# A change to a kernel

A Trainium2 kernel in Tile. Each change is traced through the code before it is run; then its result is given, and at the end why.

## The inputs

From the reference program:

~~~python
D_MODEL = 1024
BATCH = 1
SEQ = 256
DEPTH = 1
CHUNK = 64
Q_BLOCK = 128
EPS = 1e-6
ROPE_THETA = 10000.0
DA_HEADS = 4
DA_HEAD_DIM = 64
DA_V_DIM = 2 * DA_HEAD_DIM
DA_QK_WIDTH = DA_HEADS * 2 * DA_HEAD_DIM
DA_WIDTH = DA_HEADS * DA_V_DIM
HG_HEADS = 4
HG_KEY_DIM = 128
HG_V_DIM = 128
HG_WIDTH = HG_HEADS * HG_KEY_DIM
N_BRANCHES = 2
IN_SPLITS = [DA_QK_WIDTH, DA_QK_WIDTH, DA_WIDTH,
             HG_WIDTH, HG_WIDTH, HG_HEADS * HG_V_DIM, HG_HEADS * HG_V_DIM,
             D_MODEL, D_MODEL]
IN_COLS = sum(IN_SPLITS)
N_EXPERTS = 32
TOP_K = 4
D_EXPERT = D_MODEL
SWIGLU_LIMIT = 7.0
SWIGLU_ALPHA = 1.702
MOE_BLOCK = 256
kernel_name = "hybrid_diffattn_hgrn2_moe_block"
_drawn_inputs = setup_inputs
def setup_inputs(seed: int = 0) -> dict:
    key = jax.random.key(seed)
    ks = jax.random.split(key, 32)
    nrm = lambda k, shape, s: jax.random.normal(k, shape, jnp.float32) * s
    gain = lambda k, shape: 1.0 + 0.05 * jax.random.normal(k, shape, jnp.float32)
    L, D, E = DEPTH, D_MODEL, N_EXPERTS
    return {
        "x": nrm(ks[0], (BATCH, SEQ, D), 1.0),
        "c": nrm(ks[1], (BATCH, D), 1.0),
        "w_mod": nrm(ks[2], (L, D, 6 * D), 0.5 * D ** -0.5),
        "b_mod": nrm(ks[3], (L, 6 * D), 0.02),
        "norm_pre_mix": gain(ks[4], (L, D)),
        "norm_post_mix": gain(ks[5], (L, D)),
        "w_in": nrm(ks[6], (L, D, IN_COLS), D ** -0.5),
        "da_lambda_q1": nrm(ks[7], (L, DA_HEAD_DIM), 0.1),
        "da_lambda_k1": nrm(ks[8], (L, DA_HEAD_DIM), 0.1),
        "da_lambda_q2": nrm(ks[9], (L, DA_HEAD_DIM), 0.1),
        "da_lambda_k2": nrm(ks[10], (L, DA_HEAD_DIM), 0.1),
        "da_subln": gain(ks[11], (L, DA_V_DIM)),
        "hg_lb_logits": nrm(ks[12], (L + 1, HG_WIDTH), 0.1),
        "hg_norm": gain(ks[13], (L, HG_V_DIM)),
        "w_branch_a": nrm(ks[14], (L, DA_WIDTH, D), DA_WIDTH ** -0.5),
        "w_branch_b": nrm(ks[15], (L, HG_HEADS * HG_V_DIM, D), (HG_HEADS * HG_V_DIM) ** -0.5),
        "w_out": nrm(ks[16], (L, D, D), D ** -0.5),
        "norm_pre_ffn": gain(ks[17], (L, D)),
        "norm_post_ffn": gain(ks[18], (L, D)),
        "router_w": nrm(ks[19], (L, D, E), D ** -0.5),
        "router_b": nrm(ks[20], (L, E), 0.01),
        "w_gate_up": nrm(ks[21], (L, E, D, 2 * D_EXPERT), D ** -0.5),
        "b_gate_up": nrm(ks[22], (L, E, 2 * D_EXPERT), 0.02),
        "w_down": nrm(ks[23], (L, E, D_EXPERT, D), D_EXPERT ** -0.5),
        "b_down": nrm(ks[24], (L, E, D), 0.02),
    }
def setup_inputs(seed=0):
    import zlib
    import numpy as np
    out = dict(_drawn_inputs(seed))
    spreads = {}
    factors = {'da_lambda_q1': 2.699,
     'da_lambda_k1': 3.796,
     'da_lambda_q2': 8.0,
     'da_lambda_k2': 7.882,
     'hg_lb_logits': 5.893,
     'norm_post_ffn': 3.997,
     'router_b': 3.634,
     'b_gate_up': 8.0,
     'b_down': 8.0}
    for name, (base, spread) in spreads.items():
        noise = np.random.default_rng([zlib.crc32(name.encode()), seed]).standard_normal(out[name].shape)
        drawn = base * np.exp(spread * noise) if base else spread * noise
        out[name] = __import__('jax').numpy.asarray(drawn.astype(out[name].dtype))
    for name, factor in factors.items():
        out[name] = (out[name] * factor).astype(out[name].dtype)
    return out
~~~

## The kernel

This version passes the check below. Parts that the changes do not touch are left out, as marked.

~~~python
import math
from collections import deque
from contextlib import ExitStack, nullcontext
import numpy as np
import concourse.bass as bass
import concourse.tile as tile
from concourse import mybir
from concourse.masks import make_identity
from concourse._compat import with_exitstack
F32 = mybir.dt.float32
F32R = mybir.dt.float32r
BF16 = mybir.dt.bfloat16
I32 = mybir.dt.int32
AF = mybir.ActivationFunctionType
ALU = mybir.AluOpType
AX = mybir.AxisListType
ET = mybir.EngineType
PSUM = bass.MemoryType.PSUM
P = 128
D = 1024
S = 256
KD = D // P
NT = S // P
NE = 32
TOPK = 4
DFF = 1024
H = 4
EPS = 1e-6
LIMIT = 7.0
# ... lines 30 to 40 stand in the diff
LASTS = 27
NEG = float(np.finfo(np.float32).min)
@with_exitstack
def kernel_body(ctx, tc, a, out):
    nc = tc.nc
    const = ctx.enter_context(tc.tile_pool(name="const", bufs=1, side="left"))
    arena = ctx.enter_context(tc.tile_pool(name="arena", bufs=1, side="left"))
    small = ctx.enter_context(tc.tile_pool(name="small", bufs=4, side="left"))
    lctx = ExitStack()
    late = lctx.enter_context(tc.tile_pool(name="late", bufs=1, side="right"))
    psa = ctx.enter_context(tc.tile_pool(name="psa", bufs=4, space=PSUM))
    psb = ctx.enter_context(tc.tile_pool(name="psb", bufs=2, space=PSUM))
    psc = ctx.enter_context(tc.tile_pool(name="psc", bufs=2, space=PSUM))
    def bank(pool, *shape):
        t = pool.tile([P, 512], F32, name="bank")
        if not shape:
            return t
        if len(shape) == 2:
            return t[:, : shape[0] * shape[1]].rearrange("p (a b) -> p a b", b=shape[1])
        return t[:, : shape[0]]
    piece = lambda i, dt=F32: (arena if i < NA else mo).tile([P, 2048], dt, name="piece", tag=f"ar{i}", bufs=1)
    held = {}
    def ar(i):
        if i not in held:
            held[i] = piece(i)
        return held[i]
    slots = deque()
    def use(*pieces):
        slots.clear()
        slots.extend(pieces)
    def chunk(src, *shape):
        v = part(spot(), 0, *shape)
        nc.sync.dma_start(v, src)
        return v
    def spot():
        slots.rotate(-1)
        return piece(slots[-1])
    def part(t, off, *shape):
        t = ar(t) if isinstance(t, int) else t
        v = t[:, off : off + int(np.prod(shape))]
        if len(shape) == 2:
            return v.rearrange("p (a b) -> p a b", b=shape[1])
        if len(shape) == 3:
            return v.rearrange("p (a b c) -> p a b c", b=shape[1], c=shape[2])
        return v
# ... lines 86 to 92 left out
    def split(v, n, m, order=False):
        hi = late.tile([P, 2048], F32R, name="hi", bufs=3).rearrange("p (a b) -> p a b", b=m)
        (seq if order else now)(A, lambda: nc.scalar.copy(hi, v))
# ... lines 96 to 99 left out
    def split_between(v, m, before):
        hi = late.tile([P, 2048], F32R, name="hi", bufs=3).rearrange("p (a b) -> p a b", b=m)
        lo = piece(parts[0], F32R).rearrange("p (a b) -> p a b", b=m)
        parts.rotate(-1)
        for i in range(2):
            before(i)
            h = slice(2 * i, 2 * i + 2)
            seq(A, lambda: nc.scalar.copy(hi[:, h], v[:, h]))
            seq(V, lambda: nc.vector.tensor_tensor(lo[:, h], v[:, h], hi[:, h].bitcast(F32), ALU.subtract))
        return hi, lo
    def mm3(out, lhs, rhs, start, stop):
        (ah, al), (bh, bl) = lhs, rhs
        nc.tensor.matmul(out, ah, bh, start=start, stop=False, skip_group_check=True)
        nc.tensor.matmul(out, ah, bl, start=False, stop=False, skip_group_check=True)
        return nc.tensor.matmul(out, al, bh, start=False, stop=stop, skip_group_check=True)
    rows = lambda ap, r0, n: ap[r0 : r0 + n * P, :].rearrange("(k p) n -> p k n", p=P)
    as_rows = lambda ap: ap.rearrange("(r q) -> r q", q=P)
    one_row = lambda ap: ap.rearrange("(o q) -> o q", o=1)
    x = const.tile([P, NT, D], F32, name="x")
# ... lines 119 to 124 left out
    vec_rows += [(8 * i, 8 * i + 8, n) for i, n in enumerate(("norm_pre_mix", "norm_pre_ffn", "norm_post_mix", "norm_post_ffn"))]
    def mod_loads(h, between=()):
        ws, between = [], list(between)
        for i in range(KD // 2):
            w = part(piece(slots.popleft()), 0, 2, 2, 512)
            for m in range(2):
                nc.sync.dma_start(w[:, m], rows(a["w_mod"], 2 * P * i, 2)[:, :, 512 * (2 * m + h) : 512 * (2 * m + h + 1)])
# ... lines 132 to 138 left out
    ident = const.tile([P, P], F32, name="ident")
    make_identity(nc, ident)
# ... lines 141 to 145 left out
    nc.gpsimd.affine_select(out=lower, in_=ones, pattern=[[1, P]], compare_op=ALU.is_gt, fill=0.0,
                            base=0, channel_multiplier=-1)
    iota = const.tile([P, S + CA], F32, name="iota")
    nc.gpsimd.iota(iota, pattern=[[1, S + CA]], base=1, channel_multiplier=0, allow_small_or_imprecise_dtypes=True)
    xn2 = const.tile([P, NT, D], F32, name="xn2")
    acc = const.tile([P, NT, D], F32, name="acc")
    gw2 = const.tile([P, KD], F32, name="gw2")
    s2 = late.tile([P, D], F32, name="s2")
    bgu = const.tile([96, 2 * DFF], BF16, name="bgu")
    sel = const.tile([96, NE], BF16, name="sel")
# ... lines 156 to 159 left out
    posm = const.tile([P, NT, NE], F32, name="posm")
    gates = const.tile([P, NT, NE], F32, name="gates")
    counts = const.tile([1, NE + 1], I32, name="counts")
    homes = {"s0": (0, 0), "s1": (0, 1024), "s3": (1, 0), "s7": (1, 1024), "s4": (7, 0), "s8": (7, 1024),
             "s2": (s2, 0), "sx0": (xn2[:, 0], 0), "sx1": (xn2[:, 1], 0), "s5": (acc[:, 0], 0), "s6": (acc[:, 1], 0)}
    home = lambda n, *shape: part(*homes[n], *shape)
    t4 = lambda n: home(n, H, S)
    turn = {}
    def rot(n, *shape):
        t, off, size, bufs = {"t0": (4, 0, 512, 2), "t1": (4, 1024, 512, 2), "t2": (5, 0, 512, 2), "at": (5, 1024, 256, 2)}[n]
        turn[n] = (turn.get(n, -1) + 1) % bufs
        return part(t, off + size * turn[n], *shape)
    def rstd_of(ss, n, dim):
        v = small.tile([P, 8], F32, name="rs_v")[:, :n]
        r = small.tile([P, 8], F32, name="rs_r")[:, :n]
        nc.vector.tensor_scalar(v, ss, 1.0 / dim, EPS, ALU.mult, ALU.add)
        nc.gpsimd.tensor_tensor(r, v, mhalf[:, :n], ALU.pow)
        return r
    def square_mean(junk, v, ms):
        return nc.scalar.activation(junk, v, AF.Square, scale=D**-0.5, accum_out=ms)
    def rstd_of_halves(ms, order=False):
        v = small.tile([P, 1], F32, name="rh_v")
        r = small.tile([P, 1], F32, name="rh_r")
        (seq if order else now)(V, lambda: nc.vector.scalar_tensor_tensor(v, ms[:, 0:1], EPS, ms[:, 1:2], ALU.add, ALU.add))
        nc.gpsimd.tensor_tensor(r, v, mhalf[:, 0:1], ALU.pow)
        return r
    pt = bank(psb, KD)
    nc.tensor.transpose(pt, crow, ident[0:KD, 0:KD])
    csil = late.tile([P, KD], F32, name="csil")
    first = nc.scalar.activation(csil, pt, AF.Sigmoid)
    nc.vector.tensor_tensor(csil, pt, csil, ALU.mult)
    csx = late.tile([P, KD, 32], F32, name="csx")
    nc.vector.tensor_copy(csx, csil.unsqueeze(2).to_broadcast([P, KD, 32]))
    ssx = late.tile([P, NT], F32, name="ssx")
    with tc.issue_after(first.ins):
        for t in range(NT):
            nc.scalar.activation(part(2, t * D, D), x[:, t], AF.Square, accum_out=ssx[:, t : t + 1])
    rx = rstd_of(ssx, NT, D)
# ... lines 198 to 200 left out
    def mod_part(pm, i, w):
        for j in range(4):
            last = nc.tensor.matmul(pm[32 * j : 32 * j + 32], csx[:, 2 * i + j % 2], w[:, j // 2, j % 2], start=i == 0, stop=i == KD // 2 - 1)
        return last
    def mod_half(h, pm):
        m = late.tile([P, 512], F32, name="modrow")
        seq(A, lambda: nc.scalar.copy(m, pm))
        ptm = bank(psb, 4, P)
        for i in range(4):
            seq(T, lambda: nc.tensor.transpose(ptm[:, i], m[:, i * P : (i + 1) * P], ident))
        src = ptm.rearrange("p i (m k r) -> p k m i r", m=2, k=2)[..., 0]
        of_half = lambda v: v.rearrange("p (m k) -> p m k", m=2)[:, :, 4 * h : 4 * h + 4]
        seq(V, lambda: nc.vector.tensor_tensor(of_half(modc[:, 0:16]), src[:, 0], of_half(b_sh1_sc1), ALU.add))
        seq(V, lambda: nc.vector.tensor_tensor(of_half(modc[:, 0:16]), of_half(modc[:, 0:16]), src[:, 1], ALU.add))
        ks = slice(4 * h, 4 * h + 4)
        seq(V, lambda: nc.vector.scalar_tensor_tensor(sa1[:, ks], sc1[:, ks], 1.0, npm[:, ks], ALU.add, ALU.mult))
    def transposed_cols(src, kp, pool):
        ph = bank(pool, 2, S)
        for k in range(2):
            for t in range(NT):
                nc.tensor.transpose(ph[:, k, t * P : (t + 1) * P], src[:, t, (2 * kp + k) * P : (2 * kp + k + 1) * P], ident)
        return ph
    hTh, hTl = (part(piece(i, F32R), 0, KD, S) for i in (14, 15))
    def normed(kp, ph, engine):
        f = late.tile([P, 512], F32, name="f", bufs=2).rearrange("p (k s) -> p k s", k=2)
        for i in range(2):
            ki = slice(2 * kp + i, 2 * kp + i + 1)
            if engine is A:
                seq(A, lambda: nc.scalar.activation(f[:, i], ph[:, i], AF.Identity, bias=sh1[:, ki], scale=sa1[:, ki]))
            else:
                seq(V, lambda: nc.vector.tensor_scalar(f[:, i], ph[:, i], sa1[:, ki], sh1[:, ki], ALU.mult, ALU.add))
        return f
    def normed_split(kp, f):
        ks = slice(2 * kp, 2 * kp + 2)
        seq(A, lambda: nc.scalar.copy(hTh[:, ks], f))
        seq(V, lambda: nc.vector.tensor_tensor(hTl[:, ks], f, hTh[:, ks].bitcast(F32), ALU.subtract))
    def win_chunk(i, kh):
        return chunk(rows(a["w_in"], 512 * kh, 4)[:, :, 512 * i : 512 * (i + 1)], 4, 512)
# ... lines 239 to 242 left out
    def proj(w):
        pp = [bank(psa) for t in range(NT)]
        for kh, (wh, wl) in enumerate(w):
            for t in range(NT):
                ts = slice(t * P, (t + 1) * P)
                for k in range(4):
                    K = 4 * kh + k
                    mm3(pp[t], (hTh[:, K, ts], hTl[:, K, ts]), (wh[:, k], wl[:, k]), K == 0, K == KD - 1)
        return pp
    def proj_T(pp, kh, w, hs=range(H), ks=range(4)):
        wh, wl = w
        for h in hs:
            hs = slice(h * P, (h + 1) * P)
            for k in ks:
                K = 4 * kh + k
                last = mm3(pp[h // 2][:, h % 2], (wh[:, k, hs], wl[:, k, hs]), (hTh[:, K], hTl[:, K]), K == 0 and h % 2 == 0, K == KD - 1)
        return last
    pm = bank(psb)
    for i, w in enumerate(mods[:3]):
        seq(T, lambda: mod_part(pm, i, w))
    pt = bank(psb, P)
    seq(T, lambda: nc.tensor.transpose(pt, vec, ident))
    seq(V, lambda: nc.vector.tensor_copy(cols, pt))
# ... lines 266 to 278 left out
    seq(V, lambda: nc.vector.tensor_tensor(lb, lbe[:, 0], lbe[:, 1], ALU.add))
    seq(V, lambda: nc.vector.reciprocal(lb, lb))
    seq(V, lambda: nc.vector.tensor_tensor(lb, lb, lbe[:, 0], ALU.mult))
    seq(V, lambda: nc.vector.tensor_scalar(olb, lb, -1.0, 1.0, ALU.mult, ALU.add))
    seq(T, lambda: mod_part(pm, 3, mods[3]))
    ph = [transposed_cols(xn2, kp, psc) for kp in (0, 1)]
    mod_half(0, pm)
    f = [normed(kp, ph[kp], V) for kp in (0, 1)]
    pf, pq = ([bank(psa, 2, S) for hp in range(2)] for i in range(2))
    use(8, 9, 10)
    wf = split_between(win_chunk(4, 0), 512, lambda kp: normed_split(kp, f[kp]))
# ... lines 290 to 296 left out
    ph = [transposed_cols(xn2, kp, psc) for kp in (2, 3)]
    pm = bank(psb)
# ... lines 299 to 308 left out
    f = [normed(kp, ph[kp - 2], e) for kp, e in ((2, A), (3, V))]
# ... lines 310 to 312 left out
    for i, n in enumerate(("da_lambda_q1", "da_lambda_q2", "da_lambda_k1", "da_lambda_k2")):
# ... lines 314 to 329 left out
    def vec_sum(c0, rest):
# ... lines 331 to 339 left out
        def last():
            if rest is gate1:
                return gate1(ga)
            pc = bank(psb, KD)
# ... lines 344 to 363 left out
    def gate1(ga):
        for n in range(2):
            ns = slice(512 * n, 512 * (n + 1))
            nc.vector.tensor_tensor(ga[32 * n : 32 * n + 1, ns], ga[32 * n : 32 * n + 1, ns], brow[32 * n : 32 * n + 1], ALU.add)
            pg = bank(psb)
# ... lines 369 to 376 left out
        for _ in range(min(n, len(side))):
            side.popleft()()
    def roped(w, dst):
        pp = proj(w)
        for t in range(NT):
            t1, t2 = rot("t0", 8, 2, 32), rot("t1", 8, 2, 32)
            p4 = pp[t].rearrange("p (g z r) -> p g z r", g=8, z=2)
            cs = rope[:, 0, t].rearrange("p (z r) -> p z r", z=2)
# ... lines 385 to 450 left out
    for t, pp in enumerate(proj(w)):
# ... lines 452 to 481 left out
    for t, pp in enumerate(proj(win(2))):
# ... lines 483 to 485 left out
    for b in range(NT):
# ... lines 487 to 509 left out
        for h in range(H):
            nc.vector.scalar_tensor_tensor(ab[:, h], pb[:, h, 1], cf[:, h : h + 1], pb[:, h, 0], ALU.mult, ALU.add)
        an.append(ab)
        den.append(ri)
    def head_rstd(src):
        sq5 = rot("t1", 512)
        ss = small.tile([P, H], F32, name="ssb")
        nc.scalar.activation(sq5, src.rearrange("p h v -> p (h v)"), AF.Square)
        nc.vector.tensor_reduce(ss, sq5.rearrange("p (h v) -> p h v", h=H), AX.X, ALU.add)
        return rstd_of(ss, H, P)
    sg = home("s2", NT, 512)
    for t, pg in enumerate(proj(win(6))):
        nc.scalar.activation(sg[:, t], pg, AF.Sigmoid)
        nc.vector.tensor_tensor(sg[:, t], pg, sg[:, t], ALU.mult)
    aside(2)
    yb = home("s4", NT, 512)
    for t in range(NT):
        po = bank(psc, H, P)
        for h in range(H):
            hs = slice(h * P, (h + 1) * P)
            nc.tensor.matmul(po[:, h], AT[:, t, h], vi[:, t, hs], start=True, stop=False, skip_group_check=True)
            for n in range(2 * t, 2 * t + 2):
                if n:
                    r0 = (n % 2) * CH
                    nc.tensor.matmul(po[r0 : r0 + CH, h], qt[:, h, n * CH : (n + 1) * CH], St[:, n - 1, h], start=False, stop=True, skip_group_check=True)
        r = head_rstd(po)
        for h in range(H):
            hs = slice(h * P, (h + 1) * P)
            nc.vector.scalar_tensor_tensor(yb[:, t, hs], po[:, h], r[:, h : h + 1], sg[:, t, hs], ALU.mult, ALU.mult)
    siga, sigb = xn2, acc
    def gate(i, dst, n):
        for t, pp in enumerate(proj(win(i))):
            nc.scalar.activation(dst[:, t, 512 * n : 512 * (n + 1)], pp, AF.Sigmoid)
    gate(7, siga, 0)
    aside(3)
    ya = home("s0", NT, 512)
    for b in range(NT):
        po = bank(psc, H, P)
        for h in range(H):
            pat = bank(psb, b + 1, P)
            for s in range(b + 1):
                nc.tensor.transpose(pat[:, s], an[b][:, h, s * P : (s + 1) * P], ident)
            at = rot("at", b + 1, P)
            nc.scalar.copy(at, pat)
            for s in range(b + 1):
                nc.tensor.matmul(po[:, h], at[:, s], va[:, s, h * P : (h + 1) * P], start=s == 0, stop=s == b)
        oo = rot("t0", H, P)
        for h in range(H):
            nc.vector.tensor_scalar(oo[:, h], po[:, h], den[b][:, h, 0:1], None, ALU.mult)
# ... lines 559 to 561 left out
    def transposed_y(src, i, scale):
        dst = piece(i, F32R)
        dh, dl = part(dst, 0, H, S), part(dst, 1024, H, S)
        for t in range(NT):
            ts = slice(t * P, (t + 1) * P)
            pr = bank((psb, psc)[t], H, P)
            for h in range(H):
                nc.tensor.transpose(pr[:, h], src[:, t, h * P : (h + 1) * P], ident)
            f = late.tile([P, 512], F32, name="f", bufs=2).rearrange("p (h s) -> p h s", h=H)
            nc.scalar.activation(f, pr, AF.Copy, scale=scale)
            nc.scalar.copy(dh[:, :, ts], f)
# ... lines 573 to 578 left out
    for i, t in enumerate((3, 5, 2)):
        slots.insert(2 + i, t)
    gate(9, sigb, 0)
    yT.append(transposed_y(ya, 6, subs))
    for i, t in enumerate((4, 0)):
        slots.insert(4 + i, t)
# ... lines 585 to 587 left out
    for n in range(2):
        ns = slice(512 * n, 512 * (n + 1))
        wb, wa = [split(chunk(rows(a[w], 0, 4)[:, :, ns], 4, 512), 4, 512) for w in ("w_branch_b", "w_branch_a")]
        for t in range(NT):
            ts = slice(t * P, (t + 1) * P)
            for (wh, wl), (yh, yl), sig in ((wb, yT[0], sigb), (wa, yT[1], siga)):
                pp = bank(psa)
                for h in range(H):
                    last = mm3(pp, (yh[:, h, ts], yl[:, h, ts]), (wh[:, h], wl[:, h]), h == 0, h == H - 1)
                nc.vector.tensor_tensor(sig[:, t, ns], pp, sig[:, t, ns], ALU.mult)
            nc.vector.tensor_tensor(siga[:, t, ns], siga[:, t, ns], sigb[:, t, ns], ALU.add)
        if n == 0:
            with tc.issue_after(last.ins):
                side.popleft()()
    mg = siga
    slots.insert(2, 1)
    slots.insert(3, 6)
    mTh, mTl = hTh, hTl
    for kp in range(KD // 2):
        ph = transposed_cols(mg, kp, psa)
        ks = slice(2 * kp, 2 * kp + 2)
        nc.scalar.copy(mTh[:, ks], ph)
        nc.vector.tensor_tensor(mTl[:, ks], ph, mTh[:, ks].bitcast(F32), ALU.subtract)
    py = [[bank(psa) for n in range(2)] for t in range(NT)]
    junk = lambda: late.tile([P, 512], BF16, name="junk", bufs=2)
    my = late.tile([P, NT, 2], F32, name="my")
    mx = late.tile([P, NT, 2], F32, name="mx")
    def w_out_half(n):
        ns = slice(512 * n, 512 * (n + 1))
        wo = [split(chunk(rows(a["w_out"], 512 * kh, 4)[:, :, ns], 4, 512), 4, 512) for kh in range(2)]
        def times(t, ks):
            ts = slice(t * P, (t + 1) * P)
            for K in ks:
                wh, wl = wo[K // 4]
                last = mm3(py[t][n], (mTh[:, K, ts], mTl[:, K, ts]), (wh[:, K % 4], wl[:, K % 4]), K == 0, K == KD - 1)
            return last
        return times
    def square(t, n):
        return square_mean(junk(), py[t][n], my[:, t, n : n + 1])
    def gated(t, n):
        return nc.vector.tensor_tensor(py[t][n], py[t][n], gw1[:, 512 * n : 512 * (n + 1)], ALU.mult)
    rwm = late.tile([P, KD, NE], F32, name="rwm")
    lg, top = const.tile([P, NT, NE], F32, name="lg"), const.tile([P, NT, 8], F32, name="top")
    mask = const.tile([P, NT, NE], F32, name="mask")
    hT2 = [acc[:, t].rearrange("p (k s) -> p k s", k=KD) for t in range(NT)]
    def router_weights():
        nc.vector.tensor_tensor(rwm, rw, sa2.unsqueeze(2).to_broadcast([P, KD, NE]), ALU.mult)
        pl = bank(psb, NE)
        for k in range(KD):
            nc.tensor.matmul(pl, sh2[:, k : k + 1].to_broadcast([P, P]), rw[:, k], start=k == 0, stop=k == KD - 1)
        nc.vector.tensor_tensor(rb, pl, rb, ALU.add)
    def residual(t, n, r):
        ns = slice(512 * n, 512 * (n + 1))
        seq(V, lambda: nc.vector.scalar_tensor_tensor(x[:, t, ns], py[t][n], r, x[:, t, ns], ALU.mult, ALU.add))
        seq(A, lambda: square_mean(junk(), x[:, t, ns], mx[:, t, n : n + 1]))
    def rstd(ms):
        r = small.tile([P, 1], F32, name="rh_r")
        v = small.tile([P, 1], F32, name="rh_v")
        seq(V, lambda: nc.vector.scalar_tensor_tensor(v, ms[:, 0:1], EPS, ms[:, 1:2], ALU.add, ALU.add))
        nc.gpsimd.tensor_tensor(r, v, mhalf[:, 0:1], ALU.pow)
        return r
    def transposed_x(t, n):
        ph = bank(psc, 4, P)
        for k in range(4):
            seq(T, lambda: nc.tensor.transpose(ph[:, k], x[:, t, (4 * n + k) * P : (4 * n + k + 1) * P], ident))
        return ph
    def logits(t, between=lambda k: None):
        pl = bank(psb, NE)
# ... lines 656 to 659 left out
    def largest(t, pl, r2):
        seq(V, lambda: nc.vector.scalar_tensor_tensor(lg[:, t], pl, r2, rb, ALU.mult, ALU.add))
        seq(V, lambda: nc.vector.max(top[:, t], lg[:, t]))
        seq(V, lambda: nc.vector.memset(top[:, t, TOPK:8], BIG))
        rep = late.tile([P, NE], F32, name="rep", bufs=2)
        seq(V, lambda: nc.vector.match_replace(rep, top[:, t], lg[:, t], -BIG))
        seq(V, lambda: nc.vector.tensor_tensor(mask[:, t], rep, lg[:, t], ALU.not_equal))
    def slots_of(t):
        pr = bank(psb, NE)
# ... lines 669 to 687 left out
    seq(A, lambda: nc.scalar.copy(hT2[0][:, 0:4], ph[0]))
# ... lines 689 to 699 left out
    seq(A, lambda: nc.scalar.copy(hT2[1][:, 4:8], ph[1]))
    r21 = rstd(mx[:, 1])
    largest(0, pl0, r20)
    for t, r2 in enumerate((r20, r21)):
# ... lines 704 to 706 left out
    put = lambda t, pr: seq(V, lambda: nc.vector.scalar_tensor_tensor(posm[:, t], pr, 1.0, mask[:, t], ALU.add, ALU.mult))
# ... lines 708 to 710 left out
    prc = bank(psb, NE)
    for t in range(NT):
        seq(T, lambda: nc.tensor.matmul(prc, ones, mask[:, t], start=t == 0, stop=t == NT - 1))
    def count():
        seq(V, lambda: nc.vector.tensor_copy(counts[:, 0:NE], prc[0:1]))
        seq(V, lambda: nc.vector.tensor_reduce(counts[:, NE : NE + 1], prc[0:1], AX.X, ALU.max))
    def softmax():
        for t in range(NT):
            nv = small.tile([P, 1], F32, name="nv")
            nc.vector.tensor_scalar(nv, top[:, t, 0:1], -1.0, None, ALU.mult)
            ex = small.tile([P, NE], F32, name="ex", bufs=2)
            nc.scalar.activation(ex, lg[:, t], AF.Exp, bias=nv)
            nc.vector.tensor_tensor(ex, ex, mask[:, t], ALU.mult)
            gs = small.tile([P, 1], F32, name="gs")
            nc.vector.tensor_reduce(gs, ex, AX.X, ALU.add)
            nc.vector.reciprocal(gs, gs)
            nc.vector.tensor_scalar(gates[:, t], ex, gs, None, ALU.mult)
    for i, t in enumerate((14, 15, 11, 12, 13, 7)):
        slots.insert(2 + i, t)
    lctx.close()
    mo = ctx.enter_context(tc.tile_pool(name="mo", bufs=2, side="right", reuse_waits="tile"))
    for i in range(NM):
        slots.insert(8 + i, NA + i)
    nc.gpsimd.memset(acc, 0.0)
    def down_bias():
        p = spot()[0:NE]
        bdn, gT = part(p, 0, D), part(p, D, S)
        nc.sync.dma_start(bdn, a["b_down"])
        def turn():
            pg = bank(psc, S)
            for t in range(NT):
                last = nc.tensor.transpose(pg[0:NE, t * P : (t + 1) * P], gates[:, t], ident)
            nc.scalar.copy(gT, pg[0:NE])
            return last
        def add(t, n):
            ns = slice(512 * n, 512 * (n + 1))
            pc = bank(psc)
            last = nc.tensor.matmul(pc, gT[:, t * P : (t + 1) * P], bdn[:, ns], start=True, stop=True)
            nc.vector.tensor_tensor(acc[:, t, ns], acc[:, t, ns], pc, ALU.add)
            return last
        return [turn] + [lambda t=t, n=n: add(t, n) for t in range(NT) for n in range(2)]
    def slot_is(oh, t, e0, ne, s0, n):
        return nc.vector.tensor_tensor(oh, iota[:, None, s0 : s0 + n].to_broadcast([P, ne, n]),
                                       posm[:, t, e0 : e0 + ne].unsqueeze(2).to_broadcast([P, ne, n]), ALU.is_equal)
    def onehot(e0, ne, s0, n):
        oh = mo.tile([P, NT, EB, CA], F32, name="oh")
        oh = oh.rearrange("p t e c -> p t (e c)")[:, :, : ne * n].rearrange("p t (e c) -> p t e c", c=n)
        for t in range(NT):
            slot_is(oh[:, t], t, e0, ne, s0, n)
        return oh.rearrange("p t e c -> p t (e c)")
    def gathered(ph, xg, kp, cs):
        k = 2 * kp
        nc.scalar.activation(xg[:, k, cs], ph[:, 0], AF.Identity, bias=sh2[:, k : k + 1], scale=sa2[:, k : k + 1])
        nc.vector.tensor_scalar(xg[:, k + 1, cs], ph[:, 1], sa2[:, k + 1 : k + 2], sh2[:, k + 1 : k + 2], ALU.mult, ALU.add)
    def gather(oh, xg, kp, c0=0, c1=None, pool=psc):
        cs = slice(c0, c1 or oh.shape[2])
        ph = bank(pool, 2, cs.stop - c0)
        for j in range(2):
            k = 2 * kp + j
            for t in range(NT):
                last = nc.tensor.matmul(ph[:, j], xn2[:, t, k * P : (k + 1) * P], oh[:, t, cs], start=t == 0, stop=t == NT - 1)
        gathered(ph, xg, kp, cs)
        return last
    def gather_batch(e0):
        xg = mo.tile([P, KD, EB * CA], F32, name="xg")
        oh = onehot(e0, EB, 0, CA)
        return xg, [lambda kp=kp: gather(oh, xg, kp) for kp in range(KD // 2)]
    def swiglu(g, u, s):
        nc.vector.tensor_scalar(g, g, LIMIT, None, ALU.min)
        nc.scalar.activation(s, g, AF.Sigmoid, scale=ALPHA)
        nc.vector.tensor_scalar(u, u, LIMIT, -LIMIT, ALU.min, ALU.max)
        nc.vector.tensor_tensor(s, g, s, ALU.mult)
        nc.vector.scalar_tensor_tensor(s, u, 1.0, s, ALU.add, ALU.mult)
# ... lines 784 to 885 stand in the diff
        for kp in range(KD // 2):
            gather(oh, xr, kp, pool=psb)
        wg = [chunk(rows(a["w_gate_up"][e], P * k, 1), 1, 2 * DFF) for k in range(KD)]
        wd = [chunk(rows(a["w_down"][e], 2 * P * i, 2), 2, D) for i in range(4)]
        p = spot()
        at, gt, s = part(p, 0, 2, 4, P), part(p, 2 * 4 * P, S), part(p, 2 * 4 * P + S, 512)
        for h in range(2):
            for i in range(2):
                ns = slice(1024 * i + 512 * h, 1024 * i + 512 * h + 512)
                nc.tensor.matmul(pp[i], sel[:, e : e + 1].to_broadcast([96, P]), bgu[:, ns], start=True, stop=False)
# ... lines 896 to 905 stand in the diff
        for n in range(2):
            ns = slice(512 * n, 512 * (n + 1))
            py = bank(psb)
            for kk in range(KD):
                nc.tensor.matmul(py, at[:, kk // 4, kk % 4], wd[kk // 2][:, kk % 2, ns], start=kk == 0, stop=kk == KD - 1)
            nc.scalar.copy(s, py)
            for t in range(NT):
                nc.tensor.matmul(fin[t][n], gt[:, t * P : (t + 1) * P], s, start=False, stop=True, skip_group_check=True)
    def rare(fin, spare):
        for _ in range(4):
            slots.pop()
        engines = [ET.PE, ET.Activation, ET.DVE, ET.SP]
        with tc.If(nc.values_load(counts[0:1, NE : NE + 1], engines=engines, min_val=0, max_val=S) > CA):
            for e in range(NE):
                cnt = nc.values_load(counts[0:1, e : e + 1], engines=engines, min_val=0, max_val=S)
                with tc.If(cnt > CA):
                    rest_of(e, CA, fin, spare)
                    with tc.If(cnt > CA + P):
                        rest_of(e, CA + P, fin, spare)
    xg = mo.tile([P, KD, EB * CA], F32, name="xg")
    oh = mo.tile([P, NT, EB, CA], F32, name="oh")
    for t in range(NT):
        seq(V, lambda: slot_is(oh[:, t], t, 0, EB, 0, CA))
    count()
    oh = oh.rearrange("p t e c -> p t (e c)")
    ph = [bank((psc, psb)[kp % 2], 2, CA) for kp in range(KD // 2)]
    for t in range(NT):
        for k in range(KD):
            seq(T, lambda: nc.tensor.matmul(ph[k // 2][:, k % 2], xn2[:, t, k * P : (k + 1) * P], oh[:, t, 0:CA], start=t == k % 2 == 0,
                                            stop=t == NT - 1, skip_group_check=True))
    for kp in range(KD // 2):
# ... lines 937 to 997 stand in the diff
        for n in range(2):
            square_mean(sq, fin[t][n], ss[:, n : n + 1])
            seq(V, lambda: nc.vector.tensor_tensor(acc[:, t, 512 * n : 512 * (n + 1)], fin[t][n], w2[:, n], ALU.mult))
            yield
        yield rstd_of_halves(ss, True)
    def finish(t, n, r):
        ns = slice(512 * n, 512 * (n + 1))
        seq(V, lambda: nc.vector.scalar_tensor_tensor(x[:, t, ns], acc[:, t, ns], r, x[:, t, ns], ALU.mult, ALU.add))
        nc.sync.dma_start(out[t * P : (t + 1) * P, ns], x[:, t, ns])
    m0, m1 = mean(0), mean(1)
    next(m0), next(m0)
    r0 = next(m0)
    next(m1)
    finish(0, 0, r0)
    next(m1)
    r1 = next(m1)
    finish(0, 1, r0)
    finish(1, 0, r1)
    finish(1, 1, r1)
def _rope_tables():
    pos = np.arange(S, dtype=np.float32)
    inv = np.float32(10000.0) ** (-np.arange(0, 64, 2, dtype=np.float32) / np.float32(64))
    ang = (pos[:, None] * inv[None, :].astype(np.float32)).astype(np.float32)
    cos, sin = np.cos(ang).astype(np.float32), np.sin(ang).astype(np.float32)
    return np.concatenate([cos, cos], axis=1), np.concatenate([-sin, sin], axis=1)
_SHAPES = {
    "x": (S, D), "c": (D,), "w_mod": (D, 6 * D), "b_mod": (6 * D,), "norm_pre_mix": (D,), "norm_post_mix": (D,),
    "w_in": (D, 5632), "da_lambda_q1": (64,), "da_lambda_k1": (64,), "da_lambda_q2": (64,), "da_lambda_k2": (64,),
    "da_subln": (128,), "hg_lb_logits": (D,), "hg_norm": (128,), "w_branch_a": (512, D), "w_branch_b": (512, D),
    "w_out": (D, D), "norm_pre_ffn": (D,), "norm_post_ffn": (D,), "router_w": (D, NE), "router_b": (NE,),
    "w_gate_up": (NE, D, 2 * DFF), "b_gate_up": (NE, 2 * DFF), "w_down": (NE, DFF, D), "b_down": (NE, D),
}
def kernel(**inputs):
    import concourse.bacc as _bacc
    import concourse.tile as _tile
    from concourse.bass_utils import run_bass_kernel_spmd as _run
    nc = _bacc.Bacc("TRN2", target_bir_lowering=False, num_devices=1)
    arrays, args = {}, {}
    host = {n: np.ascontiguousarray(inputs[n]).reshape(s) for n, s in _SHAPES.items()}
    host["rope_cos"], host["rope_sin"] = _rope_tables()
# ... lines 1038 to 1040 left out
    out = nc.dram_tensor("out_0_dram", (S, D), F32, kind="ExternalOutput").ap()
# ... lines 1042 to 1044 left out
    return r.results[0]["out_0_dram"].reshape(1, S, D)
~~~

## The check

Each version is built for the chip and then run in the instruction-level simulator with its race detector on. The run must end, and the outputs must be finite and agree with the reference within bounds. A version can fail by a data race, a semaphore race, a deadlock, NaN or inf, wrong values, a read of memory that it has not written, or a refusal by the build. The simulator fills memory that was never written with NaN and refuses most reads of bytes that still belong to an earlier tile. Tile gives a tile its slot at its first write; tiles of one tag take their slots in the order in which the code first writes them, while other ready work may be reordered; a deadlock over slots is found when the kernel is built. The race detector takes semaphore waits and drains, with what follows from them, as order. Queue order serves between TensorE's matmuls and transposes, except in the row-tile case below; on another engine it does not order a compute instruction's write after an earlier compute instruction's read, whatever the distance. It also counts as data races, when nothing orders them, two engines on one PSUM bank and 32-partition quadrant, reads included; two matmuls from different row tiles of one tiling mode into one bank and quadrant; and two Pool instructions in which different Q7 cores both read or both write the same 16 partitions, the cores being counted from each operand's start partition. A wait on an engine's compute instruction covers its earlier compute instructions. Most reads of SBUF or PSUM bytes last written under another tensor's name are refused, padding included.

## Change 1, to the kernel above

~~~diff
--- before.py
+++ after.py
@@ -30,11 +30,10 @@
 ALPHA = 1.702
 LAMBDA_INIT = 0.8 - 0.6 * math.exp(0.0)
 CH = 64
+C = 64
+CA = 96
 U = 32
-CA = 96
-KI = (4, 8)
 EB = 2
-GB = 4
 BIG = 3.0e38
 NA = 16
 NM = 2
@@ -784,102 +783,84 @@
         return s
     quarter = lambda v, q: v.rearrange("p (h q c) -> p h q c", h=2, q=4)[:, :, q]
     halves = lambda v: v.rearrange("p (h c) -> p h c", h=2)
-    def gate_up(e, xg, wg, cnt):
-        pp = [bank(psa) for _ in range(CA // U)]
-        def bias(u):
+    def bias(e, out, m, of):
+        nc.tensor.matmul(out, sel[:, e : e + 1].to_broadcast([96, m]), of, start=True, stop=False, skip_group_check=True)
+    def gate_up_64(e, pg, pu, xg, wg, ks):
+        places = [(pg, 0), (pg, C), (pu, 0), (pu, C)]
+        if ks[0] == 0:
+            for q, (pp, r) in enumerate(places):
+                bias(e, pp[r : r + C], C, bgu[:, 512 * q : 512 * (q + 1)])
+        for k in ks:
+            for q, (pp, r) in enumerate(places):
+                nc.tensor.matmul(pp[r : r + C], xg[:, k, :C], wg[k][:, 0, 512 * q : 512 * (q + 1)],
+                                 start=False, stop=k == KD - 1, skip_group_check=True)
+    def gate_up_32(e, po, xg, wg, ks, s0):
+        if ks[0] == 0:
             for q in range(4):
-                nc.tensor.matmul(halves(pp[u][U * q : U * q + U]), sel[:, e : e + 1].to_broadcast([96, U]), quarter(bgu, q),
-                                 start=True, stop=False, skip_group_check=True)
-        def some(u, ks):
-            for k in ks:
-                for q in range(4):
-                    last = nc.tensor.matmul(halves(pp[u][U * q : U * q + U]), xg[:, k, U * u : U * u + U], quarter(wg[k][:, 0], q),
-                                            start=False, stop=k == KD - 1, skip_group_check=True)
-            return last
-        bias(0)
-        ki = KI[e > 0]
-        for kp in range(KD // ki):
-            ks = range(ki * kp, ki * kp + ki)
-            last = some(0, ks)
-            with tc.If(cnt > U):
-                if kp == 0:
-                    bias(1)
-                some(1, ks)
-                with tc.If(cnt > 2 * U):
-                    if kp == 0:
-                        bias(2)
-                    some(2, ks)
-        return pp
+                bias(e, halves(po[U * q : U * q + U]), U, quarter(bgu, q))
+        for k in ks:
+            for q in range(4):
+                nc.tensor.matmul(halves(po[U * q : U * q + U]), xg[:, k, s0 : s0 + U], quarter(wg[k][:, 0], q),
+                                 start=False, stop=k == KD - 1, skip_group_check=True)
     def transposed(act, at, n, pt=None):
-        pt = bank(psb, n, P) if pt is None else pt[:, : n * P].rearrange("p (a b) -> p a b", b=P)
+        pt = bank(psb, n, P) if pt is None else pt
         for j in range(n):
-            last = nc.tensor.transpose(pt[:, j], act[:, j * P : (j + 1) * P], ident)
-        nc.scalar.copy(at, pt)
-        return last
-    def down(at, wd):
-        py = bank(psb)
+            nc.tensor.transpose(pt[:, j], act[:, j * P : (j + 1) * P], ident)
+        for h in range(2):
+            (nc.vector.tensor_copy if h else nc.scalar.copy)(at[:, h * n // 2 : (h + 1) * n // 2], pt[:, h * n // 2 : (h + 1) * n // 2])
+    def down_64(at, wd, py):
+        for kk in range(KD):
+            half, j = divmod(kk, 4)
+            for n in range(2):
+                nc.tensor.matmul(py[C * n : C * n + C], at[:, j, C * half : C * half + C], wd[kk // 2][:, kk % 2, 512 * n : 512 * (n + 1)],
+                                 start=kk == 0, stop=kk == KD - 1, skip_group_check=True)
+    def down_32(at, wd, py):
         for kk in range(KD):
             q, j = divmod(kk, 2)
             for c in range(4):
                 nc.tensor.matmul(py[U * c : U * c + U, 0:256], at[:, j, U * q : U * q + U], wd[kk // 2][:, kk % 2, 256 * c : 256 * (c + 1)],
                                  start=kk == 0, stop=kk == KD - 1, skip_group_check=True)
-        return py
-    def placed(py, y, r):
-        for c in range(4):
-            dst, src = y[U * r : U * r + U, 256 * c : 256 * (c + 1)], py[U * c : U * c + U, 0:256]
-            nc.vector.tensor_copy(dst, src) if c % 2 else nc.scalar.copy(dst, src)
     def weigh(gd, i, t, s0):
         nc.vector.tensor_scalar(gd, iota[:, None, s0 : s0 + gd.shape[2]].to_broadcast(list(gd.shape)), posm[:, t, i : i + 1], gates[:, t, i : i + 1],
                                 ALU.is_equal, ALU.mult)
-    def weighted_group(e, gt):
-        gd = mo.tile([P, NT, GB, U], F32, name="gd", bufs=1)
+    def weights(e, gd, s0, n):
         for t in range(NT):
-            slot_is(gd[:, t], t, e, GB, 0, U)
-            nc.vector.tensor_tensor(gd[:, t], gd[:, t], gates[:, t, e : e + GB].unsqueeze(2).to_broadcast([P, GB, U]), ALU.mult)
-        def turn():
-            pt = bank(psc, NT, P)
+            weigh(gd[:, t].rearrange("p (z c) -> p z c", c=n), e, t, s0)
+    def turned(gd, gt, pt):
+        for t in range(NT):
+            nc.tensor.transpose(pt[:, t * P : (t + 1) * P], gd[:, t], ident)
+        nc.scalar.copy(gt, pt[:, :S])
+    def combine(gt, y, n):
+        for c in range(4):
+            pc = bank((psc, psb)[c // 2], NT, 256)
+            cs = slice(256 * c, 256 * (c + 1))
+            if n == U:
+                rs, src = slice(U * c, U * c + U), y[U * c : U * c + U, 0:256]
+            else:
+                h = c // 2
+                rs, src = slice(C * h, C * h + C), y[C * h : C * h + C, 256 * (c % 2) : 256 * (c % 2) + 256]
             for t in range(NT):
-                last = nc.tensor.transpose(pt[:, t], gd[:, t].rearrange("p z c -> p (z c)"), ident)
-            nc.scalar.copy(gt, pt.rearrange("p t s -> p (t s)"))
-            return last
-        return turn
-    def combine_group(gt, y):
-        def part(t, n):
-            ns = slice(512 * n, 512 * (n + 1))
-            pc = bank(psc)
-            last = nc.tensor.matmul(pc, gt[:, t * P : (t + 1) * P], y[:, ns], start=True, stop=True)
-            nc.vector.tensor_tensor(acc[:, t, ns], acc[:, t, ns], pc, ALU.add)
-            return last
-        return [lambda t=t, n=n: part(t, n) for t in range(NT) for n in range(2)]
-    def more_sum(gto, py):
-        yo = mo.tile([P, 256], F32, name="yo", tag="gdo", bufs=1)
-        nc.scalar.copy(yo, py[:, 0:256])
-        for c in range(4):
-            pc = bank((psc, psb)[c % 2], NT, 256)
-            for t in range(NT):
-                nc.tensor.matmul(pc[:, t], gto[32 * c : 32 * c + 32, t * P : (t + 1) * P], yo[32 * c : 32 * c + 32], start=True, stop=True)
-            cs = slice(256 * c, 256 * (c + 1))
+                nc.tensor.matmul(pc[:, t], gt[rs, t * P : (t + 1) * P], src, start=True, stop=True)
             nc.vector.tensor_tensor(acc[:, :, cs], acc[:, :, cs], pc, ALU.add)
-    def more_sum_into(fin, gto, py):
-        yo = mo.tile([P, KD, EB * CA], F32, name="xg").rearrange("p k c -> p (k c)")[:, :D]
-        nc.vector.memset(yo, 0.0)
-        for c in range(4):
-            nc.scalar.copy(yo[32 * c : 32 * c + 32, 256 * c : 256 * (c + 1)], py[32 * c : 32 * c + 32, 0:256])
+    def combine_into(fin, gt, y, n):
         for t in range(NT):
-            for n in range(2):
-                nc.tensor.matmul(fin[t][n], gto[:, t * P : (t + 1) * P], yo[:, 512 * n : 512 * (n + 1)], start=False, stop=True,
-                                 skip_group_check=True)
-    def more(e, u, so, wd, fin=None, pt=None):
-        ato, gto = mo.tile([P, 2, P], F32, name="ato", bufs=1), mo.tile([P, S], F32, name="gto", bufs=1)
-        transposed(so, ato, 2)
-        gdo = mo.tile([P, NT, 4, U], F32, name="gdo", bufs=1)
-        pt = bank(psc, S) if pt is None else pt[:, :S]
-        for t in range(NT):
-            weigh(gdo[:, t], e, t, U * u)
-            nc.tensor.transpose(pt[:, t * P : (t + 1) * P], gdo[:, t].rearrange("p z c -> p (z c)"), ident)
-        nc.scalar.copy(gto, pt)
-        py = down(ato, wd)
-        more_sum(gto, py) if fin is None else more_sum_into(fin, gto, py)
+            for h in range(2):
+                if n == C:
+                    nc.tensor.matmul(fin[t][h], gt[C * h : C * h + C, t * P : (t + 1) * P], y[C * h : C * h + C], start=False, stop=True,
+                                     skip_group_check=True)
+                else:
+                    for c in (2 * h, 2 * h + 1):
+                        cs = slice(256 * (c % 2), 256 * (c % 2) + 256)
+                        nc.tensor.matmul(fin[t][h][:, cs], gt[U * c : U * c + U, t * P : (t + 1) * P], y[U * c : U * c + U, 0:256],
+                                         start=False, stop=True, skip_group_check=True)
+    def out_of(at, wd, n, y, gd, gt, fin, pt):
+        py = bank(psb)
+        turned(gd, gt, bank(psc) if pt is None else pt)
+        (down_64 if n == C else down_32)(at, wd, py)
+        w = 512 if n == C else 256
+        nc.scalar.copy(y[:, : w // 2], py[:, : w // 2])
+        nc.vector.tensor_copy(y[:, w // 2 : w], py[:, w // 2 : w])
+        combine(gt, y, n) if fin is None else combine_into(fin, gt, y, n)
     def rest_of(e, s0, fin, pp):
         xr = mo.tile([P, KD, EB * CA], F32, name="xg")
         oh = onehot(e, 1, s0, P)
@@ -896,10 +877,10 @@
                 for k in range(KD):
                     nc.tensor.matmul(pp[i], xr[:, k, :P], wg[k][:, 0, ns], start=False, stop=k == KD - 1)
             transposed(swiglu(*pp, s), at[:, h], 4)
-        gd = mo.tile([P, NT, GB, U], F32, name="gd", bufs=1)
+        gd = mo.tile([P, NT, 3, C], F32, name="gd", bufs=1)
         pt = bank(psb, S)
         for t in range(NT):
-            gv = gd[:, t].rearrange("p z c -> p (z c)")
+            gv = gd[:, t, 0:2].rearrange("p z c -> p (z c)")
             weigh(gv.unsqueeze(1), e, t, s0)
             nc.tensor.transpose(pt[:, t * P : (t + 1) * P], gv, ident)
         nc.scalar.copy(gt, pt)
@@ -937,61 +918,68 @@
         gathered(ph[kp], xg, kp, slice(0, CA))
     first = [lambda kp=kp: gather(oh, xg, kp, CA) for kp in range(KD // 2)]
     softmax()
-    pend = None
+    load = lambda e: nc.values_load(counts[0:1, e : e + 1], engines=[ET.PE, ET.Activation, ET.DVE], min_val=0, max_val=S)
+    fin = pt = None
     for e in range(NE):
-        r = e % GB
-        cnt = nc.values_load(counts[0:1, e : e + 1], engines=[ET.PE, ET.Activation, ET.DVE], min_val=0, max_val=S)
+        j = e % EB
+        cnt = load(e)
         wg = [chunk(rows(a["w_gate_up"][e], P * k, 1), 1, 2 * DFF) for k in range(KD)]
         if e == LASTS:
             w2 = part(piece(slots.popleft()), 0, 2, 512)
             for n, pr in enumerate(rows_of(gw2, psc)):
                 nc.scalar.copy(w2[:, n], pr)
-        pp = gate_up(e, xg[:, :, e % EB * CA : (e % EB + 1) * CA], wg, cnt)
-        act = swiglu(pp[0][:, 0:256], pp[0][:, 256:512], mo.tile([P, 256], F32, name="s", bufs=1))
-        fill = []
-        if r == 0:
-            fill = combine_group(*pend) if pend is not None else []
-            gt = mo.tile([P, S], F32, name="gt", bufs=1)
-            fill.insert(2, weighted_group(e, gt))
-            y = mo.tile([P, D], F32, name="y", bufs=1)
-        if e == 0:
-            fill += first
-        if e % EB == 0:
+        if j == 0:
             xgn, todo = gather_batch(e + EB) if e + EB < NE else (None, [])
-            fill += todo[:1]
+            fill = (first if e == 0 else []) + todo[:2]
         elif e < NE - 1:
-            fill += todo[1:] + (down_bias() if e == LASTS else [])
-        else:
+            fill = todo[2:] + (down_bias() if e == LASTS else [])
+        xe = xg[:, :, j * CA : (j + 1) * CA]
+        pg, pu, po = bank(psa), bank(psa), bank(psa)
+        act = mo.tile([P, 512], F32, name="s", bufs=1)
+        so = mo.tile([P, 256], F32, name="so", bufs=1)
+        gd = mo.tile([P, NT, P], F32, name="gd", bufs=1)
+        gdo = mo.tile([P, NT, P], F32, name="gdo", bufs=1)
+        for ks in (range(4), range(4, KD)):
+            with tc.If(cnt > U) as many:
+                gate_up_64(e, pg, pu, xe, wg, ks)
+                with tc.If(cnt > C):
+                    gate_up_32(e, po, xe, wg, ks, C)
+                if ks[0]:
+                    swiglu(pg, pu, act)
+                    weights(e, gd, 0, C)
+                    with tc.If(cnt > C):
+                        swiglu(po[:, :256], po[:, 256:], so)
+                        weights(e, gdo, C, U)
+            with many.Else():
+                gate_up_32(e, pg, xe, wg, ks, 0)
+                if ks[0]:
+                    swiglu(pg[:, :256], pg[:, 256:], act[:, :256])
+                    weights(e, gd, 0, U)
+        if e == NE - 1:
             fin = [[bank(psc), bank(psc)], [bank(psa), bank(psa)]]
             def before(t, n):
                 return nc.tensor.matmul(fin[t][n], ident, acc[:, t, 512 * n : 512 * (n + 1)], start=True, stop=False, skip_group_check=True)
             fill = [lambda t=t, n=n: before(t, n) for t in range(NT) for n in range(2)]
-        at = mo.tile([P, 2, P], F32, name="actT", bufs=1)
-        so = mo.tile([P, 2, 256], F32, name="so", bufs=1)
-        wd = [chunk(rows(a["w_down"][e], 2 * P * i, 2), 2, D) for i in range(4)]
         for g in fill:
             g()
-        transposed(act, at, 2)
-        with tc.If(cnt > U):
-            swiglu(pp[1][:, 0:256], pp[1][:, 256:512], so[:, 0])
-            with tc.If(cnt > 2 * U):
-                swiglu(pp[2][:, 0:256], pp[2][:, 256:512], so[:, 1])
+        wd = [chunk(rows(a["w_down"][e], 2 * P * i, 2), 2, D) for i in range(4)]
         if e == NE - 1:
             spare = [bank(psa), bank(psa)]
             rare(fin, spare)
-        placed(down(at, wd), y, r)
-        with tc.If(cnt > U):
-            ends = (fin, spare[0]) if e == NE - 1 else ()
-            more(e, 1, so[:, 0], wd, *ends)
-            with tc.If(cnt > 2 * U):
-                more(e, 2, so[:, 1], wd, *ends)
-        if e % EB == EB - 1:
+            pt = spare[0]
+        at = mo.tile([P, 4, P], F32, name="actT", bufs=1)
+        y, gt = mo.tile([P, 512], F32, name="y", bufs=1), mo.tile([P, S], F32, name="gt", bufs=1)
+        with tc.If(cnt > U) as many:
+            transposed(act, at, 4)
+            out_of(at, wd, C, y, gd, gt, fin, pt)
+            with tc.If(cnt > C):
+                transposed(so, at[:, 0:2], 2)
+                out_of(at[:, 0:2], wd, U, y, gdo, gt, fin, pt)
+        with many.Else():
+            transposed(act[:, :256], at[:, 0:2], 2)
+            out_of(at[:, 0:2], wd, U, y, gd, gt, fin, pt)
+        if j == EB - 1:
             xg = xgn
-        if r == GB - 1:
-            pend = (gt, y)
-    for t in range(NT):
-        for n in range(2):
-            nc.tensor.matmul(fin[t][n], gt[:, t * P : (t + 1) * P], y[:, 512 * n : 512 * (n + 1)], start=False, stop=True, skip_group_check=True)
     def mean(t):
         sq = mo.tile([P, 512], BF16, name="fsq", tag="oh")
         ss = small.tile([P, 2], F32, name="fss")
~~~

### Trace

1. The hunks, in order.
 - Constants: `C = 64` is added, `CA = 96` is kept, and `KI` and `GB` go.
 - `gate_up` becomes `gate_up_64` and `gate_up_32`, which write psa banks `pg`, `pu` and `po`.
 - `transposed` now evacuates with two engines. `down` becomes `down_64` and `down_32`, into one psb bank.
 - `weighted_group`, `combine_group`, `more` and their kin become `weights`, `turned`, `combine`, `combine_into` and `out_of`. These use mo tags `gd`, `gdo`, `gt`, `y`, and banks of psc, psb and `fin`.
 - `rest_of`: its `gd` becomes `[P, NT, 3, C]`, still tag `gd`, `bufs=1`.
 - Main loop: weights are made during the gate/up matmuls, `rare` comes after that, and the output part follows `rare`. The final group matmuls after the loop are gone.

2. Constants. Does any printed line still use `GB` or `KI`? The `rest_of` allocation was the last user of `GB` outside the replaced block, and it now says `3, C`. No printed line keeps either name.

3. `gate_up_64`. For q=0..3 the places are `pg[0:64]`, `pg[64:128]`, `pu[0:64]`, `pu[64:128]`, with weight columns 512q. Gate features 0-511 and 512-1023 therefore land in the two halves of `pg`, and up features in `pu`. The stationary operand `xg[:, k, :C]` spans 128 rows, so these are column tiles in disjoint quadrants. The bias opens each place with `start=True`, and the Trainium skill's PSUM page states that a first matmul clears bits per bank and written quadrant, so the second half's start leaves the first half's bits alone.
 `gate_up_32` uses 32 rows per q, with halves of 256 gate and 256 up columns. This agrees with `quarter` and `halves`.

4. Second trip over k. `range(4, KD)` has `ks[0]` = 4, so no bias is issued and `swiglu` runs once, after k=7. `cnt` is the same in both trips, so the branches agree. In the large branch all 512 columns of `act` are written; in the Else only 256, and the later Else reads `act[:, :256]`. `so` and `gdo` are written under `cnt > C` and read under `cnt > C`. No unwritten read shows here.

5. `transposed` and `down_64`. `at[:, j]` holds features 512*half + 128*j + p at column 64*half + slot. For kk=5, `divmod(5, 4)` gives half 1, j 1, feature 640, which is `wd[2][:, 1]`; that is row 640. Output `py[64n:64n+64]` holds columns 512n onward. For n=2, the copy slices are `at[:, 0:1]` and `at[:, 1:2]`. Could the scalar and vector copies out of one bank collide? They are different engines on one PSUM tile, and Tile serializes same-bank pairs of two engines within a tensor.

6. `weights`, `turned` and `combine`. With n=64, `gd[:, t]` becomes [P, 2, 64], so the transposed `gt` repeats the slots at rows 0-63 and 64-127. `combine` then takes rows 64h of both `gt` and `y`. With n=32 there are four repeats and rows 32c. Each c gets its own `pc` bank, and both t matmuls in it use one row tile, so different row tiles do not share a live bank. A reused bank waits for the vector add that read it.

7. `combine_into` at e=31. For n=C, row tile 0 writes `fin[t][0]` and row tile 64 writes `fin[t][1]`: separate banks. For n=U the inner loop is `for c in (2 * h, 2 * h + 1)`. At t=0, h=0, c=0 uses `gt[0:32]` and c=1 uses `gt[32:64]`. Both write all 128 partitions of bank `fin[0][0]`, in columns 0-255 and 256-511. Those are two row tiles of 32-row mode in one bank and the same quadrants, with only queue order between them.
 The PSUM page says that different row tiles cannot access one bank at the same time and that software must synchronize them. The removed `more_sum_into` used a zero-filled full-height operand here. This is a real race when it executes. It executes for `cnt` at most 32 (Else) or above 64, but not for 33 to 64. The count of expert 31 is not known here; 256*4/32 gives a mean of 32.

8. Space in mo for changed tags, per partition.
 - Before: gd 1024, s 1024, gt 1024, y 4096, gdo 1024, ato 1024, gto 1024, actT 1024, so 2048; total 13312 bytes.
 - After: s 2048, so 1024, gd 1536 (the larger of 1024 and 2*3*64*4), gdo 1024, actT 2048, y 2048, gt 1024; total 10752 bytes.
 The pool shrinks.

9. PSUM slots at e=31. psa has 4 slots: `pg`, `pu`, `po` are last read by `swiglu` before `fin` and `spare` are written, so two for `fin[1]` and two for `spare` fit. psc's two slots go to `fin[0]`. After that `turned` uses `pt = spare[0]`, and no further psc bank is asked for. psb serves `transposed`, `py` and `rest_of` in turn. No cycle here.

10. Slots of tag `gd`, which has one slot. In the main loop `gd = mo.tile([P, NT, P], F32, name="gd", bufs=1)` is first written by `weights(e, gd, 0, C)` or `weights(e, gd, 0, U)`, inside the gate/up Ifs. Its last reads are in `out_of`, at `turned(gd, gt, ...)`.
 For e=0, and likewise for a middle e=15, the order is write, read, then the next expert's write. The next write waits for the transposes of the previous expert, which are earlier in the code, so the slot turns over.

11. e=31 for the same tag. The order in the code is: `weights` writes the loop's `gd`; then `rare(fin, spare)`; then `out_of(...)` reads that `gd`. Between them `rest_of` executes `gd = mo.tile([P, NT, 3, C], F32, name="gd", bufs=1)` and writes it through `weigh(gv.unsqueeze(1), e, t, s0)`. That is the same pool and the same tag with one slot.
 Could it be a different slot because the shape differs? Tiles of one tag share the slots, sized to the largest. The passing code's second `xg` allocation in `rest_of` relies on `name` as the tag in the same way.

12. Can the first `gd` be released before `rest_of` needs the slot? Its release depends on all its accessors, among them the transposes in `turned` after `rare`. Can that later If be scheduled ahead of `rare`? It contains `combine_into(fin, ...)`, which accumulates into the `fin` banks that `rest_of` also accumulates into through `matmul(fin[t][n], gt..., s, start=False...)`. `turned` also writes `pt = spare[0]`, which `rest_of` writes and reads earlier as `pp`. An If is scheduled as one unit, so the later block must follow `rare`.
 The cycle is therefore: `rest_of`'s `gd` write waits for the release of the loop's `gd`; the release waits for `turned` in the output If; that If waits for the `rare` block. The If in `rare` being untaken at run time does not help, because the instructions are traced and slots assigned at build.

13. Did the old code have this overlap? There `gd` belonged to `weighted_group`, was filled and turned within the fill at r=0 (e=28), and was fully read before `rare` at e=31. The move of `gd`'s transposes behind `rare`, into `out_of`, opened the overlap. `xg` and `oh`, also taken by `rest_of`, have two slots, and their main-loop readers precede `rare`. `gt`, `y` and `actT` of the loop are first written after `rare`, so they close.

14. Weighing. The slot cycle on `gd` is independent of data and schedule and is met at build. The row-tile race into `fin` needs the simulator to run and a suitable count for expert 31, so it ranks second. The forecast is a deadlock found while building, on the single `gd` slot held across `rare`.

Verdict before the run: it deadlocks (chance of passing: 4 in 100).

### Result

The version deadlocked.

~~~text
DeadlockException: Deadlock detected!
Tile gd_13722 (needed by I-13590, BassTileConditionalBlock from kernel.py::899) is waiting for a slot of tag 'gd' (without tag= or offset=, a tile's tag is its name) of pool 'mo' (bufs=1); all of that tag's slots are held by gd_13423.
If the tiles on a line above must be live at the same time, raise bufs= for their tag or give some of them another tag.
  line 1030, in kernel: with _tile.TileContext(nc) as tc:
~~~

## Trying a fix

Steps 11 and 12 found it: gd_13722, in the block I-13590, is the tile of `rest_of`; gd_13423, holding the one `gd` slot (bufs=1), is the loop's at e=31. The repair separates their tags. Step 7's row-tile race in `combine_into` is mended too.

~~~diff
--- before.py
+++ after.py
@@ -844,4 +844,9 @@
             nc.vector.tensor_tensor(acc[:, :, cs], acc[:, :, cs], pc, ALU.add)
     def combine_into(fin, gt, y, n):
+        if n == U:
+            yo = mo.tile([P, KD, EB * CA], F32, name="xg").rearrange("p k c -> p (k c)")[:, :D]
+            nc.vector.memset(yo, 0.0)
+            for c in range(4):
+                nc.scalar.copy(yo[U * c : U * c + U, 256 * c : 256 * (c + 1)], y[U * c : U * c + U, 0:256])
         for t in range(NT):
             for h in range(2):
@@ -850,8 +855,6 @@
                                      skip_group_check=True)
                 else:
-                    for c in (2 * h, 2 * h + 1):
-                        cs = slice(256 * (c % 2), 256 * (c % 2) + 256)
-                        nc.tensor.matmul(fin[t][h][:, cs], gt[U * c : U * c + U, t * P : (t + 1) * P], y[U * c : U * c + U, 0:256],
-                                         start=False, stop=True, skip_group_check=True)
+                    nc.tensor.matmul(fin[t][h], gt[:, t * P : (t + 1) * P], yo[:, 512 * h : 512 * (h + 1)], start=False, stop=True,
+                                     skip_group_check=True)
     def out_of(at, wd, n, y, gd, gt, fin, pt):
         py = bank(psb)
@@ -878,5 +881,5 @@
                     nc.tensor.matmul(pp[i], xr[:, k, :P], wg[k][:, 0, ns], start=False, stop=k == KD - 1)
             transposed(swiglu(*pp, s), at[:, h], 4)
-        gd = mo.tile([P, NT, 3, C], F32, name="gd", bufs=1)
+        gd = mo.tile([P, NT, 3, C], F32, name="gdr", bufs=1)
         pt = bank(psb, S)
         for t in range(NT):
~~~

With its own tag, the `gd` of `rest_of` no longer waits for the output If. Tag `gd` shrinks to 1024 bytes and `gdr` takes 1536, so the listed total is 11776, below the passing 13312. `yo` borrows an `xg` slot after its last loop reader and is fully zeroed, so no NaN enters; full-height matmuls remove the row-tile pair. The main risk is a hidden race in the new conditional blocks, which the simulator has not yet run. Chance of passing: 76 in 100.

The patched version passed the check.

The run confirms that the separate tag ends the slot cycle, so the patch cures the fault; it was not run on a chip. No run tested the `combine_into` hunk alone, so it is not proven. That hunk gives up the four direct 32-row matmuls per token tile for a zeroed copy and two full-height ones.

## Why change 1 failed

The message gives the rule that decides the case: without `tag=` or `offset=` a tile's tag is its name, and a tile waits while all slots of its tag are held. A slot is held until the last access of its tile, so with `bufs=1` the next tile of that tag waits for that access. If that access must follow a block which takes the tag again, the build finds a deadlock.

Before the change, `weighted_group` filled `gd` and its `turn` read it at e = 28, before `rare`.

On a chip. The build stops while the instructions are being ordered, so no program exists and nothing reaches a chip.

The trace in hindsight. The forecast was right. Steps 11 and 12 decided it.

Step 9 holds: at e = 31, after `fin`, `rest_of` takes its banks from psb and `out_of` is given `spare[0]`, so psc is not asked again.

Step 8 recounts to 13312 and 10752 bytes; the patched version adds 1536 for `gdr` and takes 512 off `gd`, which gives 11776.

The second fault, in step 7, never ran, since the build stopped first. The patched version replaces its lines, so whether the check would have met it stays open.

To carry over. When a change moves the first write of a `bufs=1` tile ahead of a block, or its last access behind it, look in that block for another tile of the same tag in the same pool, and check that the first tile's last access does not have to follow the block. With more slots the same deadlock arises once the tiles held across the block leave too few for those inside it.
